# A change to a kernel

A Trainium2 kernel in raw Bass. Each change is traced through the code before it is run; then its result is given, and at the end why.

## The inputs

From the reference program:

~~~python
D_MODEL = 1024
BATCH = 1
SEQ = 256
DEPTH = 1
HEAD_DIM = 64
GRID_W = 64
NA_HEADS = 8
NA_KH_MAX = 8
NA_KW = 16
NA_QCB = NA_KW
NA_SPAN = 2 * NA_KW
SW_HEADS = 8
SW_KV_HEADS = 2
SW_WINDOW = 128
SW_BLOCK = 128
T5_BUCKETS = 32
T5_MAX_DIST = 128
FFN_HIDDEN = -(-8 * D_MODEL // (3 * 256)) * 256
A_W = NA_HEADS * HEAD_DIM
B_QW = SW_HEADS * HEAD_DIM
B_KVW = SW_KV_HEADS * HEAD_DIM
IN_WIDTHS = [A_W, A_W, A_W, B_QW, B_KVW, B_KVW, D_MODEL, D_MODEL]
IN_WIDTH = sum(IN_WIDTHS)
IN_SPLITS = list(np.cumsum(IN_WIDTHS)[:-1])
RMS_EPS = 1e-6
NEG_INF = -1e30
CHUNK = 64
MIX_WIDTH = D_MODEL
RET_WIDTH = MIX_WIDTH // 2
RWKV_WIDTH = MIX_WIDTH - RET_WIDTH
RET_HEADS = 4
RET_HEAD_DIM = RET_WIDTH // RET_HEADS
RWKV_HEAD_DIM = 64
RWKV_HEADS = RWKV_WIDTH // RWKV_HEAD_DIM
DECAY_LORA = 64
AAA_LORA = 64
GATE_LORA = 128
RWKV_COLS = 3 * RWKV_WIDTH + DECAY_LORA + AAA_LORA + GATE_LORA
IN_COLS = 4 * RET_WIDTH + RWKV_COLS
N_GROUPS = 4
EXPERTS_PER_GROUP = 8
TOP_K = 2
def setup_inputs(seed=0):
    out = dict(first_inputs(seed))
    for name, value in second_inputs(seed + 1).items():
        if name != "x":
            out[name + "_2"] = value
    return out
def setup_inputs(seed=0):
    import zlib
    import numpy as np
    out = dict(_drawn_inputs(seed))
    spreads = {}
    factors = {'q_norm_a': 3.502,
     'k_norm_a': 3.23,
     'q_norm_b': 4.144,
     'k_norm_b': 4.974,
     'sink_b': 6.514,
     't5_table': 3.097,
     'ret_gn_gain_2': 3.738,
     'rwkv_k_k_2': 3.939,
     'rwkv_gn_gain_2': 7.001,
     'norm2_gain_2': 2.877,
     'b_route_group_2': 8.0,
     'b_route_expert_2': 3.577,
     'final_norm_gain_2': 2.852}
    for name, (base, spread) in spreads.items():
        noise = np.random.default_rng([zlib.crc32(name.encode()), seed]).standard_normal(out[name].shape)
        drawn = base * np.exp(spread * noise) if base else spread * noise
        out[name] = __import__('jax').numpy.asarray(drawn.astype(out[name].dtype))
    for name, factor in factors.items():
        out[name] = (out[name] * factor).astype(out[name].dtype)
    return out
~~~

## The kernel

This version passes the check below. Parts that the changes do not touch are left out, as marked.

~~~python
from contextlib import ExitStack
import numpy as np
import concourse.bass as bass
from concourse import mybir
F32 = mybir.dt.float32
F32R = mybir.dt.float32r
I32 = mybir.dt.int32
ALU = mybir.AluOpType
ACT = mybir.ActivationFunctionType
AX = mybir.AxisListType.X
P = 128
T = 256
# ... lines 13 to 33 left out
E = 32
EG = 4
CAP = 32
NG = E // EG
# ... lines 38 to 46 left out
    at, out = base, {}
# ... lines 48 to 129 left out
def plan_fills():
# ... lines 131 to 228 left out
    for name, who in INVERSE:
        for t in range(NT):
            add(who, "inv", name, t)
        for key in BETWEEN.get(name, ()):
# ... lines 233 to 235 left out
            elif key[0] == "mT":
# ... lines 237 to 271 left out
def build(nc, A, out):
# ... lines 273 to 281 left out
    sums = [b for b in free if b ^ 1 in free][:2 * NT]
    MB = sums + [b for b in free if b not in sums] + last
    with ExitStack() as ctx:
# ... lines 285 to 312 left out
        psum = ctx.enter_context(nc.psum_tensor("psum", [P, 8, 512], F32))
        def area(lay, name, *shape, of=None):
# ... lines 315 to 318 left out
            elif len(shape) == 3:
                v = v.rearrange("p (a b c) -> p a b c", a=shape[0], b=shape[1])
            elif len(shape) == 4:
# ... lines 322 to 343 left out
        negmax, esink, sums = (st[:, 64 + 32 * n:96 + 32 * n] for n in range(3))
# ... lines 345 to 386 left out
        S = [xn[:, c // 2, 512 + 256 * (c % 2):768 + 256 * (c % 2)].rearrange("p (i v) -> p i v", v=64) for c in range(NCH)]
        centred = piece(LM["gap"][0], P)
        PC = sb("PC", [P, 4, NCH])
        quad = [piece(QUAD * n, EG, 4 * 512) for n in range(NQ)]
        quad = [[q[:, j] for j in range(EG)] for q in quad]
# ... lines 392 to 397 left out
        G, Gw = (area(LE, n, NT, EG, CAP, of=spent) for n in ("G", "Gw"))
# ... lines 399 to 405 left out
        GT_last = [GT_pair[j // 2].rearrange("p (j t q) -> p j t q", j=2, t=NT)[:, j % 2] for j in range(EG)]
# ... lines 407 to 455 left out
        down0_filled = sem("down0_filled")
        gt_second_filled = sem("gt_second_filled")
        gt_second_ready = sem("gt_second_ready")
        quarters_ready = sem("quarters_ready")
        scatter_opened = sem("scatter_opened")
# ... lines 461 to 517 left out
        pieces_read = sem("pieces_read")
# ... lines 519 to 537 left out
        up_half_in = [sem(f"up_half_in{j}") for j in range(EG)]
        ring_in = [[sem(f"ring_in{n}_{j}") for j in range(EG)] for n in range(2)]
# ... lines 540 to 545 left out
        d1_ready = sem("d1_ready")
# ... lines 547 to 656 left out
        before, taken = [], {}
# ... lines 658 to 676 left out
        def wait_chunk_read(eng, g):
            if chunk_last[g] and chunk_last[g][0] == "half":
                eng.wait_ge(half_read, chunk_last[g][1] + 1)
            elif chunk_last[g]:
# ... lines 681 to 720 left out
        ALLQ = NG * QUADS_PER_GROUP
        SPACED = ((2, 0), (2, 1), (2, 2), (NQ, 0), (NQ, 1), (3, 3), (3, 2))
        SETS = 2 * 3
        LAST = NG // 2 - 1
        ROUND_IN = 16 * (NG // 2) * SETS // 2
        RING_END = [[16 * (NG * 3 // 2 - 2)] * EG, [16 * (NG * 3 // 2 - 1)] * (EG - 1) + [16 * (NG * 3 // 2 - 2)]]
# ... lines 727 to 741 left out
        def _(sp):
# ... lines 743 to 758 left out
            def load_set(r, pair, s, read, js=range(EG)):
                gp, kind = s // 3, ("gate", "up", "down")[s % 3]
                e0 = pair * (2 * EG) + gp * EG
                w = moe_w[kind][e0:e0 + EG] if isinstance(e0, int) else moe_w[kind][bass.ds(e0, EG)]
                w = w.rearrange("j (p k) n -> p j (k n)", p=P)
                for j in js:
                    if read is not None:
                        sp.wait_ge(pieces_read, read[j] if isinstance(read, dict) else read + (j + 1))
# ... lines 767 to 778 left out
            def moe_stream(r, first):
                if first:
# ... lines 781 to 824 left out
                    sp.wait_ge(pieces_read, 8 + 1)
# ... lines 826 to 835 left out
                    w = moe_w["up"][E - EG:E].rearrange("j (p k) n -> p j (k n)", p=P)
                    for half in range(2):
                        cols_ = slice(2048 * half, 2048 * half + 2048)
                        for j in range(EG):
                            if half == 0:
                                sp.wait_ge(pieces_read, LAST * 48 + 8 * (s - 2) + 4 + j + 1)
                            nc.sync.dma_start(slot_of(s % 2, j)[:, cols_], w[:, j, cols_]).then_inc((ring_in[s % 2], up_half_in)[half][j], 16)
                    s = SETS - 1
                    load_set(0, LAST, s, LAST * 48 + 8 * (s - 2) + 4, range(EG - 1))
                    w = moe_w["down"][E - 1].rearrange("(p k) n -> p (k n)", p=P)
                    sp.wait_ge(pieces_read, LAST * 48 + 8 * (s - 2) + 4 + EG)
                    for n, (lo, hi) in enumerate(((0, 2048), (2048, 3072), (3072, 4096))):
                        nc.sync.dma_start(slot_of(s % 2, EG - 1)[:, lo:hi], w[:, lo:hi]).then_inc(last_in[n], 16)
                else:
                    sp.wait_ge(pieces_read, r * (4 * ALLQ))
                    for s in range(SETS):
                        load_set(r, 0, s, r * (4 * ALLQ) + 8 * (s - 2) + 4 if s > 1 else None)
                    with sp.Fori(1, NG // 2) as pair:
# ... lines 854 to 868 left out
        def _(pool):
# ... lines 870 to 900 left out
            pool.wait_ge(pieces_read, 8)
            nc.gpsimd.dma_start(final_gain[0:1, :], A["final_gain"]).then_inc(gain_in, 16)
        @block.tensor
        def _(pe):
# ... lines 905 to 1138 left out
            for u in range(5):
# ... lines 1140 to 1143 left out
                elif u:
# ... lines 1145 to 1382 left out
            for name, _ in INVERSE:
                lhs, rhs, needs = steps[name]
                for t in range(NT):
                    b = begin("inv", name, t).rearrange("p (i q) -> p i q", i=8)
                    for need in needs:
                        if need == "mat A":
                            wait_emptied(pe, "mat", "A", 1)
                        elif need == "merge":
                            pe.wait_ge(merge_ready, 1)
                        elif need == "X1":
# ... lines 1393 to 1515 left out
            y_state(y1, 2, True)
            y_state(y1, 3, True)
            y_rows(y1, 2)
            y_rows(y1, 3)
            turned = [begin("mT", t, 1).rearrange("p (k q) -> p k q", q=P) for t in range(NT)]
            ahead = [begin("wo2", 0, c).rearrange("p (t n) -> p t n", t=NT) for c in range(2)]
            def turn_mixed(t):
                pe.wait_ge(mixed_ready, NT + 1 + t)
                for k, rows_ in enumerate(mixed_rows(t, 1)):
                    ins = tr(turned[t][:, k, :], rows_, ident)
                end(ins)
            def half_tile(c, t, h):
                return project_tile(ahead[c], chunk_of[("wo2", 0), c], t, range(4 * h, 4 * h + 4), fresh=t == 0 and h == 0)
            wait_emptied(pe, "mT", 0, 0)
            for c in range(2):
                wait_split(pe, chunk_of[("wo2", 0), c])
                half_tile(c, 0, 0)
            wait_emptied(pe, "mT", 1, 0)
            half_tile(0, 1, 0)
            turn_mixed(0)
            half_tile(1, 1, 0).then_inc(rows_spent, 1)
            wait_emptied(pe, "mT", 0, 1)
            half_tile(0, 0, 1)
            turn_mixed(1)
            half_tile(1, 0, 1)
            wait_emptied(pe, "mT", 1, 1)
            for j in range(4):
                if j < 2:
                    end(half_tile(j, 1, 1))
                else:
                    project(("wo2", 1, j % 2), ("wo2", 1), j % 2)
                if j:
                    resid_T(3, j - 1, ("wo2", (j - 1) // 2, (j - 1) % 2))
            last_T = begin("nt", 3, 3).rearrange("p (k q) -> p k q", q=P)
            logits = [begin("logit", t) for t in range(NT)]
            def add_logits(j):
                wait_emptied(pe, "nt", 3, j)
                for t in range(NT):
                    for k in range(2 * j, 2 * j + 2):
                        ins = mm_halves(logits[t][:, 0:36], router_in[:, k, t * P:(t + 1) * P], wr[:, k, :], k == 0, k == DK - 1)
                    if j == 3:
                        end(ins)
            add_logits(0)
            wait_emptied(pe, "wo2", 1, 1)
            for k in range(2):
                for t in range(NT):
                    ins = tr(last_T[:, NT * k + t, :], x[:, t, (6 + k) * P:(7 + k) * P], ident)
            end(ins)
            for j in range(1, 4):
                add_logits(j)
            ybank = {(t, n): psum[:, MB[2 * t + n], :] for t in range(NT) for n in range(2)}
            wait_emptied(pe, "logit", 1)
            def busy(n):
                for _ in range(n):
                    mm(psum[:, MB[4], 0:P], ident, ident, start=True, stop=True)
            for t in range(NT):
                for n in range(2):
                    ins = mm(ybank[t, n], ident, x[:, t, 512 * n:512 * n + 512], start=True, stop=False, skip_group_check=True)
                    ins.then_inc(scattered, 1)
            b = begin("rank")
            pe.wait_ge(route_ready, 1)
            mm_halves(b[:, 0:E], con("before"), selr[:, 0, :], True, True)
            mm_halves(b[:, E:2 * E], con("ones"), selr[:, 0, :], True, False)
            end(mm_halves(b[:, E:2 * E], con("before"), selr[:, 1, :], False, True))
            b = begin("count")
            for t in range(NT):
                ins = mm_halves(b[:, 0:E], con("ones"), selr[:, t, :], t == 0, t == NT - 1)
            end(ins)
            busy(3)
            wait_emptied(pe, "rank")
            def turn_shares(bank_, first):
                b = psum[:, bank_, :].rearrange("p (j t q) -> p j t q", j=2, t=NT)
                for j in range(2):
                    for t in range(NT):
                        for c in range(4):
                            ins = mm(b[32 * c:32 * c + 32, j, t, :], Gw[:, t, first + j, :], ident, start=True, stop=True)
                return ins
            def last_downs(s, set_ready):
                banks = [MB[4], MB[7], MB[6], MB[5]]
                def scatter(j, c, t):
# ... lines 1596 to 1602 stand in the diff
                        pe.wait_ge(gt_second_ready, 1)
                    for k in range(4):
                        if j == EG - 1:
                            pe.wait_ge(last_in[(0, 0, 1, 2)[k]], 16)
                        elif k == 0:
                            set_ready(s, j)
                        w = slot_of(s % 2, j)
                        for c in range(4):
# ... lines 1611 to 1638 stand in the diff
                first = isinstance(n, int) and n == 0
                def set_ready(s, j):
                    pe.wait_ge(ring_in[s % 2][j], ring_level(r, pair, s, j))
                def half_ready(m, half, j):
                    if first and (2 * m + half, j) == EXTRA:
                        pe.wait_ge(extra_in, 16)
                    elif first:
                        at, i = CELL[2 * m + half, j]
                        pe.wait_ge(quad_in[at][i], 16 * len(first_parts(at, i)))
                    elif half == 0:
                        set_ready(3 * gp + m, j)
                    elif final and m == 1:
                        pe.wait_ge(up_half_in[j], 16)
                def weights(m, half, j, lo):
                    if first:
                        return first_held(2 * m + half, j, lo)
                    return slot_of((3 * gp + m) % 2, j)[:, 2048 * half + lo:2048 * half + lo + 512]
                def gather(step):
                    bank_, ks = GATHERS[step]
                    b = psum[:, MB[bank_], :].rearrange("p (k s) -> p k s", k=4)
                    for k in ks:
                        for t in range(NT):
                            ins = mm(b[:, k - ks[0], :], xn[:, t, k * P:(k + 1) * P],
                                     G[:, t].rearrange("p e s -> p (e s)"), start=t == 0, stop=t == NT - 1)
                    ins.then_inc(gathered, 1)
                pe.wait_ge(onehot_ready, n + 1)
                gather(0)
                gather(1)
                for m in range(2):
                    for half in range(2):
                        if m == 0 and half == 1:
                            if isinstance(n, int) and n == 0:
                                wait_emptied(pe, "count")
                            gather(2)
                            gather(3)
                        for k in range(4):
                            if m == 0 and (half, k) in GATHERED_AT:
                                pe.wait_ge(xg_ready, len(GATHERS) * n + GATHERED_AT.index((half, k)) + 1)
                            for j in range(EG):
                                if k == 0:
                                    half_ready(m, half, j)
                                ins = mm(psum[32 * j:32 * j + 32, MB[4 + m], :], xg[:, 4 * half + k, 32 * j:32 * j + 32],
                                         weights(m, half, j, 512 * k), start=half == 0 and k == 0,
                                         stop=half == 1 and k == 3, skip_group_check=True)
                                if k == 3:
                                    ins.then_inc(pieces_read, 1)
                pe.wait_ge(shares_ready, n + 1)
                if final:
                    turn_shares(MB[6], 0).then_inc(gt_filled, 1)
                else:
                    b = psum[:, MB[6], 0:2 * P].rearrange("p (t q) -> p t q", t=NT)
                    for t in range(NT):
                        ins = tr(b[:, t, :], Gw[:, t].rearrange("p e s -> p (e s)"), ident)
                    ins.then_inc(gt_filled, 1)
                pe.wait_ge(h_ready, n + 1)
                b = psum[:, MB[7], :].rearrange("p (k s) -> p k s", k=4)
                for k in range(4):
                    ins = tr(b[:, k, :], hh[:, k * P:(k + 1) * P], ident)
                ins.then_inc(hT_filled, 1)
                if final:
                    turn_shares(MB[5], 2).then_inc(gt_second_filled, 1)
                pe.wait_ge(hT_ready, n + 1)
                if final:
                    last_downs(3 * gp + 2, set_ready)
                    return
                def down(j, k, half):
                    at_ = 1024 * (k % 2) + 512 * half
                    return mm(psum[32 * j:32 * j + 32, MB[4 + half], :], hhT[:, k, 32 * j:32 * j + 32],
                              weights(2, k // 2, j, at_), start=k == 0, stop=k == 3, skip_group_check=True)
                for k in range(2):
                    for half in range(2):
                        for j in range(EG):
                            if k == 0 and half == 0:
                                half_ready(2, 0, j)
                            ins = down(j, k, half)
                            if k == 1 and half == 1:
                                ins.then_inc(pieces_read, 1)
                for half in range(2):
                    for k in range(2, 4):
                        for j in range(EG):
# ... lines 1719 to 1721 left out
                            if k == 3 and half == 1:
                                ins.then_inc(pieces_read, 1)
                    if half == 0:
                        ins.then_inc(down0_filled, 1)
                pe.wait_ge(gt_ready, n + 1)
                for half in range(2):
                    pe.wait_ge((d0_ready, d1_ready)[half], n + 1)
# ... lines 1729 to 1737 left out
            def moe_round(r):
                if isinstance(r, int):
# ... lines 1740 to 1742 left out
                    with pe.Fori(0, NG // 2 - 1) as pair:
                        moe_group(r, pair, 1)
                        moe_group(r, pair + 1, 0)
                else:
                    with pe.Fori(0, NG // 2) as pair:
                        for gp in range(2):
                            moe_group(r, pair, gp)
            def last_group():
                moe_group(0, NG // 2 - 1, 1, final=True)
# ... lines 1752 to 1763 left out
        def _(act):
# ... lines 1765 to 2111 left out
            def moe_group(r, pair, gp):
                n = r * NG + pair * 2 + gp
                base = r * (4 * ALLQ) + pair * 48 + gp * 24
                act.wait_ge(pieces_read, base + 8)
# ... lines 2116 to 2118 left out
                act.wait_ge(down0_filled, n + 1)
                fn(dd[:, 0, :], psum[:, MB[4], :], ACT.Copy).then_inc(d0_ready, 1)
            def moe_round(r):
                with act.Fori(0, NG // 2) as pair:
# ... lines 2123 to 2127 left out
            with act.If(most > CAP):
                with act.Fori(1, ROUNDS) as r:
                    with act.If(most > r * CAP):
                        moe_round(r)
                        act.wait_ge(scattered, r * (4 * NG) + (4 + 4 * NG))
                        fn(st[:, 12:13], eps_col[:, 0:1], ACT.Copy)
            fn(warm[:], eps_col[:, 0:1], ACT.Sqrt)
            for t in range(NT):
                act.wait_ge(scattered, 4 * NG + 2 * (t + 1))
# ... lines 2137 to 2149 left out
        def _(dve):
# ... lines 2151 to 2320 left out
            for br in range(2):
# ... lines 2322 to 2324 left out
                for n in range(2):
# ... lines 2326 to 2337 left out
                    elif br:
# ... lines 2339 to 2341 left out
                    elif n == 0:
# ... lines 2343 to 2674 left out
            def one_hot(es):
                slots = con("slot").unsqueeze(1).unsqueeze(1).to_broadcast([P, NT, EG, CAP])
                tt(G, slots, rank[:, :, es].unsqueeze(3).to_broadcast([P, NT, EG, CAP]), ALU.is_equal).then_inc(onehot_ready, 1)
            one_hot(slice(0, EG))
# ... lines 2679 to 2684 left out
            def moe_group(r, pair, gp_, final=False):
                n = r * NG + pair * 2 + gp_
                base = r * (4 * ALLQ) + pair * 48 + gp_ * 24
                e0 = pair * (2 * EG) + gp_ * EG
                es = slice(e0, e0 + EG) if isinstance(e0, int) else bass.ds(e0, EG)
# ... lines 2690 to 2701 left out
                tt(Gw, G, comb[:, :, es].unsqueeze(3).to_broadcast([P, NT, EG, CAP]), ALU.mult).then_inc(shares_ready, 1)
                gathered_part(2)
                gathered_part(3)
                dve.wait_ge(pieces_read, base + 16)
# ... lines 2706 to 2710 left out
                if final:
# ... lines 2712 to 2714 left out
                    for j, bank_, ready in ((1, MB[7], d1_ready), (2, MB[6], quarters_ready), (3, MB[5], quarters_ready)):
                        dve.wait_ge(pieces_read, base + 16 + 2 * (j + 1))
# ... lines 2717 to 2719 left out
                dve.wait_ge(pieces_read, base + 24)
                nc.vector.tensor_copy(dd[:, 1, :], psum[:, MB[5], :]).then_inc(d1_ready, 1)
# ... lines 2722 to 2726 left out
            def moe_round(r):
                if isinstance(r, int):
                    moe_group(r, 0, 0)
                    held_count.append(dve.value_load(cnt[0:1, 0:1], min_val=0, max_val=T))
                    with dve.Fori(0, NG // 2 - 1) as pair:
                        moe_group(r, pair, 1)
                        moe_group(r, pair + 1, 0)
                    moe_group(r, NG // 2 - 1, 1, final=True)
                else:
                    with dve.Fori(0, NG // 2) as pair:
# ... lines 2737 to 2743 left out
            with dve.If(most > CAP):
                with dve.Fori(1, ROUNDS) as r:
                    with dve.If(most > r * CAP):
# ... lines 2747 to 2750 left out
                        dve.wait_ge(scattered, r * (4 * NG) + (4 + 4 * NG))
# ... lines 2752 to 2763 left out
            dve.wait_ge(scattered, 4 * NG + 4)
# ... lines 2765 to 2780 left out
    two = lambda a: np.concatenate([a[0], a[0]])[:, None]
# ... lines 2782 to 2809 left out
~~~

## The check

Each version is built for the chip and then run in the instruction-level simulator with its race detector on. The run must end, and the outputs must be finite and agree with the reference within bounds. A version can fail by a data race, a semaphore race, a deadlock, NaN or inf, wrong values, a read of memory that it has not written, or a refusal by the build. The simulator fills memory that was never written with NaN and refuses most reads of bytes that still belong to an earlier tile. The race detector takes semaphore waits and drains, with what follows from them, as order. Queue order serves between TensorE's matmuls and transposes, except in the row-tile case below; on another engine it does not order a compute instruction's write after an earlier compute instruction's read, whatever the distance. It also counts as data races, when nothing orders them, two engines on one PSUM bank and 32-partition quadrant, reads included; two matmuls from different row tiles of one tiling mode into one bank and quadrant; and two Pool instructions in which different Q7 cores both read or both write the same 16 partitions, the cores being counted from each operand's start partition. A wait on an engine's compute instruction covers its earlier compute instructions. Most reads of SBUF or PSUM bytes last written under another tensor's name are refused, padding included.

## Change 1, to the kernel above

~~~diff
--- before.py
+++ after.py
@@ -1596,7 +1596,7 @@
                     r = slice(32 * c, 32 * c + 32)
                     return mm(ybank[t, c // 2][:, 256 * (c % 2):256 * (c % 2) + 256], GT_last[j][r, t, :], d_last[j][r],
                               start=False, stop=False, skip_group_check=True)
-                for j in range(EG):
+                def down_of(j):
                     if j == 2:
                         pe.wait_ge(gt_ready, NG)
                     elif j == 3:
@@ -1611,28 +1611,30 @@
                             at_ = 1024 * k + 256 * c
                             ins = mm(psum[32 * c:32 * c + 32, banks[j], 0:256], hhT[:, k, 32 * j:32 * j + 32], w[:, at_:at_ + 256],
                                      start=k == 0, stop=k == 3, skip_group_check=True)
-                        if k == 1:
+                        if k == 1 or (j, k) == (0, 2):
                             ins.then_inc(pieces_read, 1)
+                    ins.then_inc(pieces_read if j else down0_filled, 1)
+                def scatters(j):
                     if j == 0:
-                        ins.then_inc(down0_filled, 1)
                         pe.wait_ge(gt_ready, NG)
                         pe.wait_ge(d0_ready, NG)
+                    elif j == 1:
+                        pe.wait_ge(d1_ready, NG)
                     else:
-                        ins.then_inc(pieces_read, 1)
-                        if j == 1:
-                            pe.wait_ge(d1_ready, NG)
-                        else:
-                            pe.wait_ge(quarters_ready, j - 1)
+                        pe.wait_ge(quarters_ready, j - 1)
                     for c, t in ((0, 0), (2, 0), (1, 1), (3, 1)):
                         ins = scatter(j, c, t)
-                        if (j, c) == (0, 0):
-                            ins.then_inc(pieces_read, 1)
                     ins.then_inc(scatter_opened, 1)
                     pe.wait_ge(scatter_opened, j + 1)
                     for c, t in ((1, 0), (3, 0), (0, 1), (2, 1)):
                         ins = scatter(j, c, t)
                         if j == EG - 1:
                             ins.then_inc(scattered, 1)
+                down_of(0)
+                for j in range(EG):
+                    if j < EG - 1:
+                        down_of(j + 1)
+                    scatters(j)
             def moe_group(r, pair, gp, final=False):
                 n = r * NG + pair * 2 + gp
                 base = r * (4 * ALLQ) + pair * 48 + gp * 24
~~~

### Trace

1. The diff, hunk by hunk.
 - `for j in range(EG):` becomes `def down_of(j)`. The waits on `gt_ready` (j 2) and on the hidden j 3 line (`gt_second_ready`) stay in front of the downs.
 - `if k == 1` becomes `if k == 1 or (j, k) == (0, 2)`, an increment of `pieces_read`. The closing increment is `pieces_read if j else down0_filled`.
 - `def scatters(j)` takes the waits on `gt_ready`, `d0_ready`, `d1_ready` and `quarters_ready`. The `pieces_read` increment on scatter (0, 0) is removed.
 - The new order on the PE queue is down0, down1, scat0, down2, scat1, down3, scat2, scat3. It was down0, scat0, down1, scat1, down2, scat2, down3, scat3.
 - Banks: downs write `banks = [MB[4], MB[7], MB[6], MB[5]]`. Scatters write `ybank`, which is `MB[0]` to `MB[3]`.

2. Does the count of `pieces_read` still mean the same?
 - Before: j 0 gave k 1 plus scatter (0, 0), that is 2. Each of j 1 to 3 gave k 1 plus the end, that is 2. The total was 8.
 - After: j 0 gives k 1 and k 2, that is 2. The others give 2 each, so the total is again 8.
 - DVE waits `base + 16 + 2 * (j + 1)`: base+20 for j 1, base+22 for j 2, base+24 for j 3.
 - In the new order base+20 is reached by the last matmul of down1, base+22 by that of down2 and base+24 by that of down3. Each wait is met exactly by the end of its own down, so the copies read finished sums.
 - No instruction carries two increments: (0, 2) is a k 2 matmul, and the closing increment sits on k 3.

3. Can the SP queue now overwrite a weight slot too early? The waits of later rounds are `r * (4 * ALLQ)`, and the last increment of the group is still the end of down3, after every weight read. The j 0 increment at k 2 precedes the k 3 read of slot j 0. The printed SP waits for the last sets stop at `LAST * 48 + 8 * (s - 2) + 4 + EG`. With s 5 that is 32 past `LAST * 48`, below the 40 at which the final group's downs begin (gp 1 adds 24, plus 16). No printed load depends on the moved increment.

4. Is there a deadlock?
 - down2 waits `gt_ready` NG, which follows `gt_filled`, given before any down. down3 waits `gt_second_ready`, which follows `gt_second_filled`, also given earlier. Its producer is in unprinted lines.
 - scat0 needs `d0_ready`, from ACT after `down0_filled`, which down0 gives. scat1 needs `d1_ready`, from DVE after base+20. scat2 needs `quarters_ready` 1 after base+22, and scat3 needs 2 after base+24.
 - Every awaited down stands earlier in the PE queue, so there is no cycle here.

5. Do the downs collide with the evacuating copies in PSUM? While ACT reads `MB[4]`, PE writes `MB[7]` in down1. While DVE reads `MB[7]`, PE writes `MB[6]` in down2. While DVE reads `MB[6]`, PE writes `MB[5]` in down3. The banks differ each time. `MB[6]` and `MB[5]` held the turned shares, and the waits kept at j 2 and j 3 guard them. That closes bank sharing between engines.

6. Where does `d_last[j]` live, now that the copy of j overlaps down j+1? Its definition is left out, so only the order can be stated. The copies no longer wait for the preceding scatters, but nothing printed puts `d_last` over `hhT` or a weight slot.

7. Which row tiles do the scatters use? `r = slice(32 * c, 32 * c + 32)` selects the contraction partitions, so the operand rows put scatter c on row tile 32c. The output spans all partitions of `ybank[t, c // 2]`. So c 0 and c 1 write one bank from two row tiles, in different columns (0:256 and 256:512), and c 2 and c 3 do likewise. The Trainium skill's PSUM page states that two TensorE writes from different row tiles of one tiling mode into one bank and quadrant collide, disjoint columns being no protection, and that software must order them.

8. Order inside one `scatters(j)`:
 - First half: (0,0) to bank (0,0) from row tile 0; (2,0) to bank (0,1) from tile 2; (1,1) to bank (1,0) from tile 1; (3,1) to bank (1,1) from tile 3. Four separate banks.
 - `ins.then_inc(scatter_opened, 1)` and `pe.wait_ge(scatter_opened, j + 1)` follow.
 - Second half: (1,0), (3,0), (0,1), (2,1), the same four banks from the other row tiles. The wait covers the first half, so this seam is closed.

9. What orders the second half of scat j before the first half of scat j+1? (1,0) of scat j writes bank (0,0) from row tile 1, and (0,0) of scat j+1 writes that bank from row tile 0. `scatter_opened` does not help: its wait for j+1 comes after the first half of j+1, and nothing in the second half increments it.
 - Old order: scat3 waited `quarters_ready` 2, from the DVE copy that waited for the end of down3, an instruction queued after scat2. A wait covers earlier instructions of that engine, so scat2 was complete. The same held for scat0 to scat1 and for scat1 to scat2.
 - New order: down3 stands before scat2. `quarters_ready` 2 proves down3 finished, along with scat1 and older work. It proves nothing about scat2.

10. Is the seam closed by something else? From scat0 to scat1 the full-row matmuls of down2 stand between, and from scat1 to scat2 those of down3. Whether these count as order for row tiles is open. From scat2 to scat3 the last trip of the loop runs `if j < EG - 1` false, so no down stands between. The queue holds the second half of scat2, then `pe.wait_ge(quarters_ready, 2)`, then (0,0) of scat3. That wait can already be met while scat2 runs, because the copy of j 3 depends only on down3.
 - The unordered pairs are (1,0) against (0,0) in bank (0,0), (3,0) against (2,0) in bank (0,1), (0,1) against (1,1) in bank (1,0), and (2,1) against (3,1) in bank (1,1).
 - Queue order is no answer, because these are different row tiles of one tiling mode.

11. What about the last readers? `scattered` is incremented four times in the second half of scat3, as before, and the final ACT and DVE reads wait on it. The count is unchanged.

12. Weighing: counts, deadlock and evacuation close. What remains is the seam between scat2 and scat3, where the hoisted down3 no longer carries order past scat2. It is present in the single final group on every run and does not depend on the routing. The forecast is a race report on the `ybank` banks, as TensorE writes from different row tiles.

Verdict before the run: it fails with a data race (chance of passing: 6 in 100).

### Result

The version failed with a data race.

~~~text
PsumBankConflict: PSUM bank conflict (core 0): PE WRITE(psum) and the earlier PE WRITE(psum) both use PSUM bank 0, partitions 0-31, and nothing orders them: the earlier instruction is PE instruction #4911 and engine PE is only synchronized with PE instructions through #4910. PSUM collision: two Tensor Engine matmuls from different row tiles (stationary operands at SBUF partitions 32 and 0, tiling mode 32x128) write the same PSUM bank quadrant (partitions 0-127 and 0-127) without ordering. The PE array runs different row tiles of one tiling mode concurrently; on trn2 this is NRT error 1004 (PSUM_COLLISION) at 4 or more fp32 columns per matmul and silently wrong sums at 1-2 columns.
Prior Instruction I-6576 :  PE Matmult wait:S[scatter_opened]>=1 out=[dt.float32@psum_set+256:[[4096, 128], [1, 256]]] in=[dt.float32@featL_set+66560:[[2048, 32], [1, 256]], dt.float32@featT_set+67072:[[2048, 32], [1, 128]]] start_tensor_calc=False stop_tensor_calc=False tile_size=(32, 128) tile_position=(32, 0) 
Current Instruction I-6599 :  PE Matmult wait:S[d1_ready]>=8 out=[dt.float32@psum_set:[[4096, 128], [1, 256]]] in=[dt.float32@featL_set+1536:[[2048, 32], [1, 256]], dt.float32@featT_set+1792:[[2048, 32], [1, 128]]] start_tensor_calc=False stop_tensor_calc=False tile_size=(32, 128) tile_position=(0, 0) 
~~~

## Trying a fix

Step 9 found this seam. I-6576, after `scatter_opened` 1 and on rows at 32, is (1, 0) of scat0; I-6599, after `d1_ready` 8 and on rows at 0, is (0, 0) of scat1. So for the checker the downs that step 10 left open do not order them. The fix gives every seam its own wait.

~~~diff
--- before.py
+++ after.py
@@ -1623,12 +1623,16 @@
                     else:
                         pe.wait_ge(quarters_ready, j - 1)
+                    if j:
+                        pe.wait_ge(scatter_opened, 2 * j)
                     for c, t in ((0, 0), (2, 0), (1, 1), (3, 1)):
                         ins = scatter(j, c, t)
                     ins.then_inc(scatter_opened, 1)
-                    pe.wait_ge(scatter_opened, j + 1)
+                    pe.wait_ge(scatter_opened, 2 * j + 1)
                     for c, t in ((1, 0), (3, 0), (0, 1), (2, 1)):
                         ins = scatter(j, c, t)
                         if j == EG - 1:
                             ins.then_inc(scattered, 1)
+                    if j < EG - 1:
+                        ins.then_inc(scatter_opened, 1)
                 down_of(0)
                 for j in range(EG):
~~~

Each half of a scatter now ends with an increment that the next half awaits: levels 1 to 7, all reached by earlier PE instructions, so no deadlock. Scatter 3 keeps only `scattered` in its second half, so no instruction carries two increments. The downs stay hoisted. The remaining risks are the left-out placement of `d_last`, whose copies now run beside other downs, and any left-out use of `scatter_opened`. Both look small. Chance of passing: 90 in 100.

The patched version passed the check.

The pass confirms that waits of 2, 4 and 6 on `scatter_opened` order the three seams and that the hoisted downs stay legal; the patched version was not run on a chip. It cures the fault. It rules out any overlap of one scatter's second half with the next one's first half, which the kernel before change 1 did not have either. No seam's wait was tested alone, and the pass does not prove each one needed.

## Why change 1 failed

The rule, in the message and in the Trainium skill's PSUM page, is that writes from different row tiles of one tiling mode into one bank and quadrant need ordering by software. Before the change, the wait for a copy of down j+1, queued after scatter j, supplied it. A chip may be exposed: the page gives error 1004 from 4 fp32 columns, and 256 are written. No chip run shows whether any seam overlaps.

The trace in hindsight. Step 9 decided it. It spells out the lost order for scatter 3 only, but the same holds for scatters 1 and 2. Step 10 left the seams from scatter 0 to 1 and from 1 to 2 open because full-row matmuls stand between. The message settles the first: 16 down2 matmuls lie there and the checker still reports it. Step 12 is false in "What remains is the seam between scat2 and scat3", since the seam from scatter 0 to 1 is unordered too and is met first, and the one from 1 to 2 has the same form. Steps 4 and 6 rested on left-out lines for the producer of `gt_second_ready` and for `d_last`; the pass of the patched version shows neither at fault.

To carry over. When work is hoisted ahead in a TensorE queue, recheck what each later wait still proves complete: a wait whose producer moved in front of row-tiled matmuls no longer orders them against the next row tile's write to the same bank.
